# A change to a kernel

A Trainium2 kernel in Tile for eight cores. Each change is traced through the code before it is run; then its result is given, and at the end why.

## The inputs

From the reference program:

~~~python
D_MODEL = 1024
BATCH = 1
SEQ = 2048
DEPTH = 1
GRID_W = 64
CTX_LEN = 256
POOL_GROUPS = 4
POOL_GROUP_DIM = 128
POOL_WIDTH = POOL_GROUPS * POOL_GROUP_DIM
POOL_WINDOWS = (2, 4, 8, 16)
DIFF_HEADS = 4
DIFF_HEAD_DIM = 64
DIFF_WIDTH = DIFF_HEADS * 2 * DIFF_HEAD_DIM
GQA_HEADS = 8
GQA_KV_HEADS = 2
GQA_HEAD_DIM = 64
GQA_GROUP = GQA_HEADS // GQA_KV_HEADS
GQA_WIDTH = GQA_HEADS * GQA_HEAD_DIM
GQA_KV_WIDTH = GQA_KV_HEADS * GQA_HEAD_DIM
N_BRANCHES = 3
BRANCH_WIDTH = 512
IN_SPLITS = (POOL_WIDTH, POOL_WIDTH, DIFF_WIDTH, DIFF_WIDTH, DIFF_WIDTH, DIFF_WIDTH,
             GQA_WIDTH, GQA_KV_WIDTH, GQA_KV_WIDTH, GQA_WIDTH, N_BRANCHES * D_MODEL)
IN_WIDTH = 2 * POOL_WIDTH + 4 * DIFF_WIDTH + 2 * GQA_WIDTH + 2 * GQA_KV_WIDTH + N_BRANCHES * D_MODEL
ROPE_AXIS_DIM = 32
ROPE_BASE = 10000.0
Q_BLOCK = 128
NORM_EPS = 1e-6
kernel_name = "hybrid_pool_diffattn_gqa_diffusion_block"
_first_inputs = setup_float32
_narrow_inputs = setup_float32
~~~

The reference program's inputs, by name, type and shape, before any split over the cores:

~~~text
x: bfloat16 [1, 2048, 1024]
c: bfloat16 [1, 1024]
ctx: bfloat16 [1, 256, 1024]
c_ctx: bfloat16 [1024]
ada_w: bfloat16 [1, 1024, 3072]
ada_b: bfloat16 [1, 3072]
norm_g: bfloat16 [1, 1024]
w_in: bfloat16 [1, 1024, 7424]
pool_w: bfloat16 [1, 4, 128, 128]
pool_scale: bfloat16 [1, 512]
diff_q_norm: bfloat16 [1, 64]
diff_k_norm: bfloat16 [1, 64]
diff_lambda: bfloat16 [1, 4, 64]
diff_subln: bfloat16 [1, 128]
gqa_q_norm: bfloat16 [1, 64]
gqa_k_norm: bfloat16 [1, 64]
w_branch: bfloat16 [1, 3, 512, 1024]
w_out: bfloat16 [1, 1024, 1024]
~~~

## The kernel

This version passes the check below. Parts that the changes do not touch are left out, as marked.

~~~python
import numpy as np
import concourse.bass as bass
from concourse import mybir
from concourse.kernels.custom_comms.operand import get_peer_info
from concourse.libnrt import PhysicalAddress
from concourse.replica_groups import logical_to_physical_core_id
F32 = mybir.dt.float32
BF = mybir.dt.bfloat16
FH = mybir.dt.float16
I32 = mybir.dt.int32
AF = mybir.ActivationFunctionType
OP = mybir.AluOpType
X = mybir.AxisListType.X
GROUPS = [list(range(8))]
EPS = 1e-6
ALL = ("core_a", "core_b", "hbm")
WINDOWS = (2, 4, 8, 16)
VW = 2 * 66 + 4 * 130
V1 = 132
def input_shard_spec():
    return {
        "ctx": (None, ALL, None),
        "ada_w": (None, None, ALL),
        "ada_b": (None, ALL),
    }
def _tables():
# ... lines 27 to 43 left out
    return (np.ascontiguousarray(rope.reshape(8, 128, 256), np.float32),
            np.ascontiguousarray(inv_cnt.reshape(8, 1, 1024), np.float16),
            np.ascontiguousarray(mask.reshape(8, 1, 16), np.float32))
def _route(arm, src, dst):
    base = arm.logical - arm.logical % 8
    a, b = (PhysicalAddress.from_phys(logical_to_physical_core_id(base + r, 0), node_id=0) for r in (src, dst))
    return get_peer_info(a, b)
def kernel(tc, ins, outs):
    nc = tc.nc
    V, A, G, PE, SY = nc.vector, nc.scalar, nc.gpsimd, nc.tensor, nc.sync
# ... lines 54 to 62 left out
    recv = [[nc.dram_tensor(f"recv_rows{q}{h}", [7, 128, 512], BF) for h in range(2)] for q in range(2)]
    from contextlib import ExitStack
    with ExitStack() as es:
        const = es.enter_context(tc.tile_pool(name="const", bufs=1))
        sm = es.enter_context(tc.tile_pool(name="sm", bufs=4))
        wp = es.enter_context(tc.tile_pool(name="wp", bufs=6))
        pB = es.enter_context(tc.tile_pool(name="pB", bufs=3, space=bass.MemoryType.PSUM))
        pA = es.enter_context(tc.tile_pool(name="pA", bufs=1, space=bass.MemoryType.PSUM))
        es.enter_context(tc.manual_schedule(engines={mybir.EngineType.PE}))
        ee = es.enter_context(ExitStack())
        early = ee.enter_context(tc.tile_pool(name="early", bufs=1))
        wk = ee.enter_context(tc.tile_pool(name="wk", bufs=2))
        def two(name="two"):
            return pB.tile([128, 2, 512], F32, name=name, tag="s")
        def bank(name="bank", shape=(128, 512), dt=F32):
            return pB.tile(list(shape), dt, name=name, tag="s")
        cc = const.tile([128, 2, 8], BF, name="cc")
        SY.dma_start(out=cc[:, 0, :], in_=ins["c"][0].rearrange("(p k) -> p k", p=128))
        SY.dma_start(out=cc[:, 1, :], in_=ins["c_ctx"][:].rearrange("(p k) -> p k", p=128))
        aw = wp.tile([128, 8, 384], BF, name="aw", tag="wc")
        SY.dma_start(out=aw[:], in_=ada_w[0].rearrange("(p k) n -> p k n", p=128))
        ab = early.tile([1, 384], BF, name="ab")
        SY.dma_start(out=ab[:], in_=ada_b[:, :])
        xs = early.tile([48, 1024], BF, name="xs")
        SY.dma_start(out=xs[16:48, :], in_=ctx[0])
        pid = nc.sync.partition_id()
        x0 = [const.tile([128, 1024], BF, name=f"x0_{t}") for t in range(2)]
        for t in range(2):
            SY.dma_start(out=x0[t][:], in_=x[0, bass.ds(pid * 256 + t * 128, 128), :])
        SY.dma_start(out=xs[0:8, :], in_=x[0, bass.ds((pid * 256 + 2040) % 2048, 8), :])
        SY.dma_start(out=xs[8:16, :], in_=x[0, bass.ds((pid * 256 + 256) % 2048, 8), :])
        ident = const.tile([128, 128], FH, name="ident")
        SY.dma_start(out=ident[:], in_=id_d[:, :])
        RW = 1664 + 512
        rows = early.tile([1, RW], BF, name="rows")
        G.dma_start(out=rows[:, 0:1024], in_=ins["norm_g"][:, :])
        for i, nm in enumerate(("diff_k_norm", "gqa_k_norm", "diff_q_norm", "gqa_q_norm")):
            G.dma_start(out=rows[:, 1664 + 64 * i:1728 + 64 * i], in_=ins[nm][0:1, :])
        G.dma_start(out=rows[:, 1024:1536], in_=ins["pool_scale"][:, :])
        G.dma_start(out=rows[:, 1536:1664], in_=ins["diff_subln"][:, :])
        G.dma_start(out=rows[:, 1920:2176], in_=ins["diff_lambda"][0:1].rearrange("o a d -> o (a d)"))
        def wchunk(c0, n, after=None):
            if n == 512:
                w = wp.tile([128, 8, 512], BF, name="wc", tag="wc")
            else:
                w = early.tile([128, 8, n], BF, name="wn")
            if n == 512 and c0 >= 4352:
                return w
            if after is not None:
                V.tensor_copy(w[:, 0, 0:1], after)
            SY.dma_start(out=w[:, :, 0:n], in_=w_in[:, :, c0:c0 + n])
            return w
        ones = const.tile([128, 128], FH, name="ones")
        V.memset(ones[:], 1.0)
        v_mine = const.tile([128, 2, VW], BF, name="v_mine")
        vc_mine = const.tile([32, VW], BF, name="vc_mine")
        G.memset(v_mine[:], 1.0)
        G.memset(vc_mine[:], 1.0)
        def rsqrt(ms, shape, tag):
            y = sm.tile(shape, F32, name="rs_y", tag=tag + "y")
            a = sm.tile(shape, F32, name="rs_a", tag=tag + "a")
            V.tensor_single_scalar(a[:].bitcast(I32), ms.bitcast(I32), 1, op=OP.logical_shift_right)
            V.tensor_scalar(out=y[:].bitcast(I32), in0=a[:].bitcast(I32), scalar1=-1.0, scalar2=float(0x5F3759DF), op0=OP.mult, op1=OP.add)
            for _ in range(2):
                V.tensor_mul(out=a[:], in0=y[:], in1=y[:])
                V.scalar_tensor_tensor(out=a[:], in0=a[:], scalar=-0.5, in1=ms, op0=OP.mult, op1=OP.mult)
                V.scalar_tensor_tensor(out=y[:], in0=a[:], scalar=1.5, in1=y[:], op0=OP.add, op1=OP.mult)
            return y
        th = sm.tile([128, 2, 8], F32, name="c_th")
        A.activation(th[:], cc[:], AF.Tanh, scale=0.5)
        V.tensor_scalar(out=th[:], in0=th[:], scalar1=1.0, scalar2=0.5, op0=OP.add, op1=OP.mult)
        cact = const.tile([128, 8, 2], FH, name="cact")
        V.tensor_mul(out=cact[:].rearrange("p k v -> p v k"), in0=th[:], in1=cc[:])
# ... lines 136 to 140 left out
        ada_mine = const.tile([128, 6], F32, name="ada_mine")
        V.tensor_copy(ada_mine[:], adap[:, 0:6])
        ada = const.tile([128, 8, 6], F32, name="ada")
        w_dk = wchunk(1536, 512, after=ada_mine[:, 0:1])
        w_gkv = wchunk(3584, 256)
        rope = early.tile([128, 2, 2, 64], F32, name="rope")
        SY.dma_start(out=rope[:], in_=rope_d[bass.ds(pid, 1), :, :].rearrange("o p (t s d) -> (o p) t s d", t=2, s=2))
# ... lines 148 to 150 left out
        hmask = const.tile([128, 16], F32, name="hmask")
        SY.dma_start(out=hmask[:], in_=mask_d[bass.ds(pid, 1), 0, :].to_broadcast([128, 16]))
        with tc.collective(replica_groups=GROUPS, shared_outs=[ada[:]], sems=1) as cc1:
            inc = cc1.remote_dma_broadcast_einops(ada[:], ada_mine[:], remote_sem=cc1.sems[0], repeat="R p f -> S p R f")
            cc1.wait_inc(cc1.sems[0], inc, acquire=[ada[:]])
        mod = ada[:].rearrange("p r (j v) -> p (r j) v", v=2)
        ss = const.tile([128, 3], F32, name="ss")
        G.memset(ss[:], 1.0)
        xr = ((x0[0], 128), (x0[1], 128), (xs, 48))
        for i, (t_, P) in enumerate(xr):
            sq = wk.tile([128, 1024], BF, name="sq", tag="sq")
# ... lines 162 to 165 left out
        ms = sm.tile([128, 3], F32, name="ms")
        V.tensor_scalar(out=ms[:], in0=ss[:], scalar1=1.0 / 1024, scalar2=EPS, op0=OP.mult, op1=OP.add)
        rs = rsqrt(ms[:], [128, 3], "x")
        xn = []
        for i, (t_, P) in enumerate(xr):
            n_ = early.tile([P, 1024], FH, name=f"xn{i}")
# ... lines 172 to 176 left out
        cols = const.tile([128, 13], F32, name="cols")
# ... lines 178 to 180 left out
        gf = early.tile([128, 4, 64], F32, name="gf")
        dl = early.tile([128, 4, 64], F32, name="dl")
# ... lines 183 to 185 left out
        ra = early.tile([128, 4, 2, 64], FH, name="ra")
        rb = early.tile([128, 4, 2, 64], FH, name="rb")
        gs = early.tile([128, 4, 64], F32, name="gs")
# ... lines 189 to 195 left out
        sc1 = const.tile([128, 2, 8], F32, name="sc1")
        for v in range(2):
            V.scalar_tensor_tensor(out=sc1[:, v, :], in0=mod[:, 8:16, v], scalar=1.0, in1=cols[:, 0:8], op0=OP.add, op1=OP.mult)
        hT = const.tile([128, 8, 304], FH, name="hT")
        for k2 in range(4):
            hp = pB.tile([128, 2, 512], FH, name="hp", tag="s")
# ... lines 202 to 206 left out
            for j in range(2):
# ... lines 208 to 212 left out
                V.tensor_scalar(out=hT[:, k, 272:304], in0=hp[:, j, 272:304], scalar1=sc1[:, 1, k:k + 1], scalar2=mod[:, k, 1:2], op0=OP.mult, op1=OP.add)
        def proj(dst, P, lo, w, n, c0=0):
            for k in range(8):
                PE.matmul(dst, lhsT=hT[:, k, lo:lo + P], rhs=w[:, k, c0:c0 + n], start=(k == 0), stop=(k == 7))
        def rotate(src, P, heads, t, tag):
            nh = sum(n for n, _ in heads)
            raw = wk.tile([128, 640], FH, name="raw", tag="raw")
            sq = wk.tile([128, 640], F32, name="hsq", tag="hsq")
# ... lines 221 to 223 left out
            r = early.tile([128, 640], FH, name="rot", tag=tag)
            t2 = wk.tile([128, 640], FH, name="ht2", tag="ht2")
# ... lines 226 to 240 left out
            return sq, r, t2
        def sums(sq, P, nh, dst):
            V.reduce_sum(dst, sq[:P, 0:nh * 64].rearrange("p (h d) -> p h d", d=64), axis=X)
        kT_mine = const.tile([128, 5, 288], FH, name="kT_mine")
        hk = const.tile([128, 3, 10], F32, name="hk")
# ... lines 246 to 257 left out
        V.tensor_scalar(out=hk[:], in0=hk[:], scalar1=1.0 / 64, scalar2=EPS, op0=OP.mult, op1=OP.add)
        rk = rsqrt(hk[:].rearrange("p a b -> p (a b)"), [128, 30], "k")
        def keys_out():
            kns = []
            for i, (lo, P, t, col) in enumerate(krows):
                kn = wk.tile([128, 640], FH, name="kn", tag="kn")
                V.tensor_mul(out=kn[:P].rearrange("p (h d) -> p h d", d=64), in0=kr[i][:P].rearrange("p (h d) -> p h d", d=64), in1=rk[:P, 10 * i:10 * i + 10, None].to_broadcast([P, 10, 64]))
                kp = bank("kt", (128, 5, 128), FH)
                for b in range(5):
                    PE.transpose(kp[:, b, 0:P], kn[:P, b * 128:(b + 1) * 128], ident[0:P, 0:P])
                A.copy(kT_mine[:, :, col:col + P], kp[:, :, 0:P])
        def values(lo, P, dst):
            p = two("vp")
            proj(p[:P, 0, :], P, lo, w_dv, 512)
            proj(p[:P, 1, 0:128], P, lo, w_gkv, 128, 128)
            A.copy(dst[:, V1:VW].rearrange("p (h d) -> p h d", d=130)[:, :, 0:128], p[:P, 0, :].rearrange("p (h d) -> p h d", d=128))
            A.copy(dst[:, 0:V1].rearrange("p (h d) -> p h d", d=66)[:, :, 0:64], p[:P, 1, 0:128].rearrange("p (h d) -> p h d", d=64))
        qT = const.tile([128, 8, 256], FH, name="qT")
        hq = const.tile([128, 4, 8], F32, name="hq")
        qr = []
        def query_rows(a, w, kind, t):
            p = two("qp")
            proj(p[:, 0, :], 128, t * 128, w, 512)
            sq, r, t2 = rotate(p[:, 0, :], 128, ((8, kind),), t, f"rq{a}{t}")
            sums(sq, 128, 8, hq[:, 2 * a + t, :])
            V.tensor_add(out=r[:, 0:512], in0=r[:, 0:512], in1=t2[:, 0:512])
            qr.append(r)
        query_rows(0, w_dq, 2, 0)
        query_rows(0, w_dq, 2, 1)
        keys_out()
        query_rows(1, w_gq, 3, 0)
        query_rows(1, w_gq, 3, 1)
        values(0, 128, v_mine[:, 0, :])
        values(128, 128, v_mine[:, 1, :])
        values(272, 32, vc_mine[:])
        hqa = hq[:].rearrange("p t h -> p (t h)")
        V.tensor_scalar(out=hqa, in0=hqa, scalar1=1.0 / 64, scalar2=EPS, op0=OP.mult, op1=OP.add)
        rq_ = rsqrt(hqa, [128, 32], "q")
        qns = []
        for a in range(2):
            for t in range(2):
                qn = early.tile([128, 640], FH, name="qn", tag=("rk0", "rk1", "rk2", "qn3")[2 * a + t])[:, 0:512]
# ... lines 300 to 307 left out
        def queries_out():
            for a, t, qn in qns:
                kp = bank("qt", (128, 4, 128), FH)
                for b in range(4):
                    PE.transpose(kp[:, b, :], qn[:, b * 128:(b + 1) * 128], ident[:])
                A.copy(qT[:, 4 * a:4 * a + 4, t * 128:(t + 1) * 128], kp[:])
        kT = const.tile([128, 8, 5, 288], FH, name="kT")
        v_all = const.tile([128, 8, 2, VW], BF, name="v_all")
        vc_all = const.tile([128, 2, VW], BF, name="vc_all")
        with tc.collective(replica_groups=GROUPS, shared_outs=[kT[:], v_all[:], vc_all[:]], sems=3) as c2:
            i0 = c2.remote_dma_broadcast_einops(kT[:].rearrange("p r b t -> p r (b t)"), kT_mine[:].rearrange("p b t -> p (b t)"), remote_sem=c2.sems[0], repeat="R p f -> S p R f")
            i2 = c2.remote_dma_broadcast_einops(v_all[:].rearrange("p r b t -> p r (b t)"), v_mine[:].rearrange("p b t -> p (b t)"), remote_sem=c2.sems[1], repeat="R p f -> S p R f")
            i1 = sum(c2.remote_dma_broadcast_einops(vc_all[:, j, :], vc_mine[16 * j:16 * j + 16, :], remote_sem=c2.sems[2], repeat="R p f -> S (R p) f") for j in range(2))
            c2.wait_inc(c2.sems[0], i0, acquire=[kT[:]])
            c2.wait_inc(c2.sems[1], i2, acquire=[v_all[:]])
            c2.wait_inc(c2.sems[2], i1, acquire=[vc_all[:]])
        kc = const.tile([128, 5, 2, 128], FH, name="kc")
        for b in range(5):
            V.tensor_copy(kc[:, b, :, :].rearrange("p j (r i) -> p j r i", i=16), kT[:, :, b, 256:288].rearrange("p r (j i) -> p j r i", i=16))
        sg = const.tile([128, 12, 256], FH, name="sg")
        tg = const.tile([128, 24, 256], FH, name="tg")
        wcache = {}
        def gate_proj(p, w, hf):
            for j in range(2):
                b = 2 * hf + j
                for k in range(8):
                    PE.matmul(p[:, j * 256:(j + 1) * 256], lhsT=w[:, k, b * 128:(b + 1) * 128], rhs=hT[:, k, 0:256], start=(k == 0), stop=(k == 7))
        w_sg = [wchunk(c0, 512) for c0 in (512, 2560, 3840)]
        icnt = const.tile([128, 4, 256], FH, name="icnt")
        pw = const.tile([128, 4, 128], BF, name="pw")
        def silu_gate(br, hf, pool):
            p = bank("gate")
            gate_proj(p, w_sg[br], hf)
            tt = pool.tile([128, 512], FH, name="gth", tag="gth")
            A.activation(tt[:], p[:], AF.Tanh, scale=0.5)
            V.scalar_tensor_tensor(out=sg[:, br * 4 + 2 * hf:br * 4 + 2 * hf + 2, :].rearrange("p b t -> p (b t)"), in0=tt[:], scalar=1.0, in1=p[:], op0=OP.add, op1=OP.mult)
        def merge_gate(c6, hf):
            c0 = 4352 + 512 * c6
            p = bank("mgate")
            gate_proj(p, wcache[c0], hf)
            A.activation(tg[:, c6 * 4 + 2 * hf:c6 * 4 + 2 * hf + 2, :].rearrange("p b t -> p (b t)"), p[:], AF.Tanh, scale=0.5)
        def load_merge(c6, k2):
            c0 = 4352 + 512 * c6
            if k2 == 0:
                wcache[c0] = wchunk(c0, 512)
            ks = slice(4 * k2, 4 * k2 + 4)
            SY.dma_start(out=wcache[c0][:, ks, :], in_=w_in[:, ks, c0:c0 + 512])
        lp = early.tile([128, 2, 64], F32, name="lp")
        V.tensor_mul(out=lp[:], in0=dl[:, 0::2, :], in1=dl[:, 1::2, :])
        ls = sm.tile([128, 2], F32, name="ls")
        V.reduce_sum(ls[:], lp[:], axis=X)
        A.activation(ls[:], ls[:], AF.Exp)
        nlam = const.tile([128, 1], F32, name="nlam")
        V.scalar_tensor_tensor(out=nlam[:], in0=ls[:, 1:2], scalar=-0.2, in1=ls[:, 0:1], op0=OP.add, op1=OP.subtract)
        silu_gate(0, 0, early)
        silu_gate(0, 1, early)
        silu_gate(1, 0, early)
        silu_gate(1, 1, early)
        queries_out()
        ee.close()
        late = es.enter_context(tc.tile_pool(name="late", bufs=1, reuse_waits="tile"))
        wk = es.enter_context(tc.tile_pool(name="wk2", bufs=2, reuse_waits="tile"))
        ptp = es.enter_context(tc.tile_pool(name="ptp", bufs=3, reuse_waits="tile"))
        ttp = es.enter_context(tc.tile_pool(name="ttp", bufs=6, reuse_waits="tile"))
        gb = const.tile([128, 1024], FH, name="gb")
        def gate_row():
            p = two("gb")
            for j in range(8):
                gd = wk.tile([128, 128], FH, name="gd", tag="gd")
                V.tensor_scalar(out=gd[:], in0=ident[:], scalar1=mod[:, 16 + j, 0:1], scalar2=0.5, op0=OP.mult, op1=OP.mult)
                PE.matmul(p[:, j // 4, (j % 4) * 128:(j % 4 + 1) * 128], lhsT=ones[:], rhs=gd[:], start=True, stop=True)
            A.copy(gb[:], p[:].rearrange("p a t -> p (a t)"))
        pscale = const.tile([128, 4], F32, name="pscale")
        G.tensor_scalar(out=pscale[:], in0=cols[:, 8:12], scalar1=0.5, scalar2=1.0, op0=OP.mult, op1=OP.mult)
        subln = const.tile([128, 1], F32, name="subln")
        G.tensor_scalar(out=subln[:], in0=cols[:, 12:13], scalar1=0.8 * 0.5, scalar2=1.0, op0=OP.mult, op1=OP.mult)
        G.tensor_tensor(out=hT[:, :, 256:272], in0=hT[:, :, 256:272], in1=hmask[:, None, :].to_broadcast([128, 8, 16]), op=OP.mult)
        bT = [const.tile([128, 4, 256], BF, name=f"bT{i}") for i in range(3)]
        pls = {}
        w_pool = wchunk(0, 512)
        SY.dma_start(out=icnt[:], in_=cnt_d[bass.ds(pid, 1), 0, :].to_broadcast([128, 1024]).rearrange("p (g t) -> p g t", g=4))
        SY.dma_start(out=pw[:], in_=ins["pool_w"][0].rearrange("g c d -> c g d"))
        def pool_u2(g2):
            p = two("u")
            for j in range(2):
                g = 2 * g2 + j
                for k in range(8):
                    PE.matmul(p[:, j, 0:272], lhsT=w_pool[:, k, g * 128:(g + 1) * 128], rhs=hT[:, k, 0:272], start=(k == 0), stop=(k == 7))
            for j in range(2):
                pool_u(2 * g2 + j, p[:, j, :])
        def pool_u(g, p):
            win = WINDOWS[g]
            u = wk.tile([128, 272], F32, name="u", tag="u")
            A.copy(u[:, 8:264], p[:, 0:256])
            A.copy(u[:, 0:8], p[:, 256:264])
            A.copy(u[:, 264:272], p[:, 264:272])
            cur, n, s = u, 272, 1
            while s < win:
                nx = late.tile([128, 272], F32, name="ws", tag=f"ws{s.bit_length() % 2}")
                n -= s
                G.tensor_tensor(out=nx[:, 0:n], in0=cur[:, 0:n], in1=cur[:, s:s + n], op=OP.add)
                cur, s = nx, 2 * s
            st = 8 - win // 2
            a_ = late.tile([128, 256], F32, name="pa", tag="pa")
            G.tensor_tensor(out=a_[:], in0=cur[:, st:st + 256], in1=icnt[:, g, :], op=OP.mult)
            pl = late.tile([128, 256], FH, name=f"pl{g}")
            G.tensor_tensor(out=pl[:], in0=a_[:], in1=u[:, 8:264], op=OP.subtract)
            pls[g] = pl
        def pool_mix():
            p2 = two("mix")
            for g in range(4):
                PE.matmul(p2[:, g // 2, (g % 2) * 256:(g % 2 + 1) * 256], lhsT=pw[:, g, :], rhs=pls[g][:], start=True, stop=True)
            for g in range(4):
                V.scalar_tensor_tensor(out=bT[0][:, g, :], in0=p2[:, g // 2, (g % 2) * 256:(g % 2 + 1) * 256], scalar=pscale[:, g:g + 1], in1=sg[:, g, :], op0=OP.mult, op1=OP.mult)
        ysum = late.tile([128, 2, 8, 128], F32, name="ysum")
        wb = {}
        wo = {}
        def load_wo(hf, k2):
            if k2 == 0:
                wo[hf] = wp.tile([128, 8, 512], BF, name="wo", tag="wc")
            ks = slice(4 * k2, 4 * k2 + 4)
            SY.dma_start(out=wo[hf][:, ks, :], in_=w_out[0].rearrange("(k p) n -> p k n", p=128)[:, ks, hf * 512:(hf + 1) * 512])
        def scale_wo(hf, k):
            G.tensor_tensor(out=wo[hf][:, k, :].bitcast(FH), in0=wo[hf][:, k, :], in1=gb[:, hf * 512:(hf + 1) * 512], op=OP.mult)
        def load_wb(i, k2):
            if k2 == 0:
                wb[i] = wp.tile([128, 4, 1024], BF, name=f"wb{i}", tag="wc")
            bs = slice(2 * k2, 2 * k2 + 2)
            SY.dma_start(out=wb[i][:, bs, :], in_=w_branch[0, i].rearrange("(b p) n -> p b n", p=128)[:, bs, :])
        zps = {}
        def branch_mm(i, qt, blocks, part=0):
            if part == 0:
                zps[i, qt] = two("z")
            p = zps[i, qt]
            for m in range(8):
                for c in blocks:
                    PE.matmul(p[:, m // 4, (m % 4) * 128:(m % 4 + 1) * 128], lhsT=wb[i][:, c, m * 128:(m + 1) * 128], rhs=bT[i][:, c, qt * 128:(qt + 1) * 128], start=(part == 0 and m % 4 == 0 and c == blocks[0]), stop=(part != 0 or len(blocks) == 4) and m % 4 == 3 and c == blocks[-1], skip_group_check=True)
        def branch(i, qt, dst=None):
            if (i, qt) not in zps:
                branch_mm(i, qt, (0, 1, 2, 3))
            p = zps.pop((i, qt))
            for mh in range(2):
                t_ = tg[:, i * 8 + mh * 4:i * 8 + mh * 4 + 4, qt * 128:(qt + 1) * 128]
                p3 = p[:, mh, :].rearrange("p (m t) -> p m t", t=128)
                acc = ysum[:, qt, mh * 4:mh * 4 + 4, :]
                if i == 0:
                    V.scalar_tensor_tensor(out=acc, in0=t_, scalar=1.0, in1=p3, op0=OP.add, op1=OP.mult)
                else:
                    z = wk.tile([128, 4, 128], F32, name="z", tag="z")
                    V.scalar_tensor_tensor(out=z[:], in0=t_, scalar=1.0, in1=p3, op0=OP.add, op1=OP.mult)
                    if dst is None:
                        G.tensor_tensor(out=acc, in0=acc, in1=z[:], op=OP.add)
                    else:
                        V.tensor_add(out=dst[:, mh * 4:mh * 4 + 4, :], in0=acc, in1=z[:])
        ys, ress = {}, {}
        def last_branch(qt):
            ys[qt] = late.tile([128, 8, 128], BF, name="y", tag="y")
            if qt == 0:
                branch_mm(2, qt, (0, 1, 2, 3))
            else:
                branch_mm(2, qt, (1, 3), 1)
            branch(2, qt, ys[qt])
        def project_out(qt):
            res = wk.tile([128, 1024], BF, name="res", tag="res")
            for hf in range(2):
                p = bank("res")
                for k in range(8):
                    PE.matmul(p[:], lhsT=ys[qt][:, k, :], rhs=wo[hf][:, k, :].bitcast(FH), start=(k == 0), stop=(k == 7))
                hs = slice(hf * 512, (hf + 1) * 512)
                V.tensor_add(out=res[:, hs], in0=p[:], in1=x0[qt][:, hs])
            ress[qt] = res
        def send(qt):
            rq, res = recv[qt], ress[qt]
            out4 = out[0].rearrange("(r q p) (h n) -> q h r p n", q=2, p=128, h=2)[qt]
            with tc.collective(replica_groups=GROUPS, shared_outs=[rq[0][:], rq[1][:]], sems=2, alternate_barrier_sems=True) as c3:
                for arm in tc.SwitchCoreId([mybir.EngineType.Pool], n=128):
                    rank = arm.logical % 8
                    if rank == 0:
                        total = sum(_route(arm, r, 0).peer_dma_mask.bit_count() for r in range(1, 8))
                        c3.wait_entry_barrier(synchronizes=[rq[0][:], rq[1][:]])
                        for hf in range(2):
                            c3.wait_inc(c3.sems[hf], total, acquire=[rq[hf][:]])
                            G.dma_start(out=out4[hf, 1:8], in_=rq[hf][:])
                    else:
                        to = _route(arm, rank, 0)
                        for hf in range(2):
                            c3.remote_dma(rq[hf][rank - 1], res[:, hf * 512:(hf + 1) * 512], remote_sem=c3.sems[hf], pid=to.peer_pid, routing_id=to.peer_routing_id, dma_engine_mask=to.peer_dma_mask)
            SY.dma_start(out=out[0, qt * 128:(qt + 1) * 128, :], in_=res[:])
        units = [(qt, blk) for qt in range(2) for blk in range(8)]
        mxs, nmx, pts, avs = {}, {}, {}, {}
        ofs, onq = {}, {}
        def S(i):
            u, g = divmod(i, 5)
            qt, blk = units[u]
            kb = min(blk, 4)
            n = 512 if g < 4 else 256
            if g == 0:
                mxs[u] = sm.tile([128, 2, 5], F32, name="mx", tag="mx")
            s = two("sc")
            for m in range(2):
                r = slice(64 * m, 64 * m + 64)
                rhs = kT[r, 2 * g:2 * g + 2, kb, 0:256] if g < 4 else kc[r, kb, :, :]
                PE.matmul(s[:, m, 0:n], lhsT=qT[r, blk, qt * 128:(qt + 1) * 128], rhs=rhs, start=True, stop=True)
            V.reduce_max(mxs[u][:, :, g:g + 1], s[:, :, 0:n], axis=X)
            if g == 4:
                nmx[u] = sm.tile([128, 2], F32, name="nmx", tag="nmx")
                V.tensor_reduce(out=nmx[u][:], in_=mxs.pop(u)[:], axis=X, op=OP.max, negate=True)
        def P(i):
            u, g = divmod(i, 5)
            qt, blk = units[u]
            kb = min(blk, 4)
            n = 512 if g < 4 else 256
            st = two("st")
            for m in range(2):
                r = slice(64 * m, 64 * m + 64)
                rhs = kT[r, 2 * g:2 * g + 2, kb, 0:256] if g < 4 else kc[r, kb, :, :]
                PE.matmul(st[:, m, 0:n], lhsT=qT[r, blk, qt * 128:(qt + 1) * 128], rhs=rhs, start=True, stop=True)
            pt = ptp.tile([128, 1024], BF, name="pt", tag="pt")
            for m in range(2):
                A.activation(pt[:, m * n:(m + 1) * n], st[:, m, 0:n], AF.Exp, bias=nmx[u][:, m:m + 1])
            tt = ttp.tile([128, 8, 128], BF, name="tt", tag="tt")
            if i == 0:
                V.memset(kT_mine[0:1, 0, 0:1], 0.0)
                V.tensor_copy(v_mine[0:1, 0, 0:1], kT_mine[0:1, 0, 0:1])
                V.tensor_copy(vc_mine[0:1, 0:1], v_mine[0:1, 0, 0:1])
                V.tensor_tensor(out=tt[0:1, 0, 0:1], in0=vc_mine[0:1, 0:1], in1=v_all[0:1, 0, 0, 0:1], op=OP.add)
# ... lines 534 to 536 left out
        def AV(i):
# ... lines 538 to 540 left out
            if g == 0:
                avs[u] = pA.tile([128, 2, 512], F32, name="av", tag="av")
# ... lines 543 to 552 left out
        def post0(u):
            blk = units[u][1]
            w = 129 if blk < 4 else 65
            av2 = wk.tile([128, 2, 2, 129], F32, name="av2", tag="av2")
            A.copy(av2[:, :, :, 0:w], avs.pop(u)[:, :, 0:258].rearrange("p a (m e) -> p a m e", m=2)[:, :, :, 0:w])
            av = wk.tile([128, 2, 129], F32, name="avh", tag="avh")
            G.tensor_tensor(out=av[:, :, 0:w], in0=av2[:, 0, :, 0:w], in1=av2[:, 1, :, 0:w], op=OP.add)
            pst[u] = av
        def post1(u):
            blk = units[u][1]
            w = 129 if blk < 4 else 65
            av = pst[u]
            r_ = sm.tile([128, 2], F32, name="r_", tag="r_")
            V.reciprocal(r_[:], av[:, :, w - 1])
            if blk < 4:
                V.tensor_mul(out=r_[:, 1:2], in0=r_[:, 1:2], in1=nlam[:])
            pst[u] = av, r_
        def post2(u):
            qt, blk = units[u]
            av, r_ = pst.pop(u)
            if blk < 4:
                if blk == 0:
                    ofs[qt] = (late.tile([128, 4, 128], F32, name="o", tag="o"), late.tile([128, 4, 128], F32, name="osq", tag="osq"))
                o, sq = ofs[qt]
                t2 = wk.tile([128, 128], F32, name="ot2", tag="ot2")
# ... lines 578 to 581 left out
            else:
                if blk == 4:
                    onq[2, qt] = wk.tile([128, 512], FH, name="on", tag="on")
# ... lines 585 to 588 left out
        def subnorm(qt):
            o, sq = ofs[qt]
            ms = sm.tile([128, 4], F32, name="oms", tag="oms")
            V.reduce_sum(ms[:], sq[:], axis=X)
            V.tensor_scalar(out=ms[:], in0=ms[:], scalar1=1.0 / 128, scalar2=EPS, op0=OP.mult, op1=OP.add)
            rs = rsqrt(ms[:], [128, 4], "o")
            on = wk.tile([128, 512], FH, name="on", tag="on")
            for h in range(4):
                G.tensor_scalar(out=on[:, h * 128:(h + 1) * 128], in0=o[:, h, :], scalar1=rs[:, h:h + 1], scalar2=1.0, op0=OP.mult, op1=OP.mult)
            onq[1, qt] = on
        def flip(br, qt, blocks):
            n = len(blocks)
            op_ = bank("op", (128, n, 128), FH)
            for i, c in enumerate(blocks):
                PE.transpose(op_[:, i, :], onq[br, qt][:, c * 128:(c + 1) * 128], ident[:])
            d = 1 if n == 4 else 2
            s0 = slice(blocks[0], blocks[0] + (n - 1) * d + 1, d)
            g0 = slice(br * 4 + blocks[0], br * 4 + blocks[0] + (n - 1) * d + 1, d)
            V.scalar_tensor_tensor(out=bT[br][:, s0, qt * 128:(qt + 1) * 128], in0=op_[:], scalar=(subln[:] if br == 1 else 0.5), in1=sg[:, g0, qt * 128:(qt + 1) * 128], op0=OP.mult, op1=OP.mult)
        LEAD, D = 7, 4
        plan = {}
        def at(step, f, *a):
            plan.setdefault(step, []).append((f, a))
        for f, a in ((load_merge, 0), (load_merge, 1)):
            f(a, 0)
            f(a, 1)
        for n, f, a in ((0, load_wb, 0), (3, load_merge, 2), (7, load_merge, 3), (11, load_wb, 1), (18, load_merge, 4), (24, load_merge, 5), (33, load_wb, 2), (39, load_wo, 0), (45, load_wo, 1)):
            at(n, f, a, 0)
            at(n + 2, f, a, 1)
        fill = [(silu_gate, 2, 0, late), (silu_gate, 2, 1, late), (pool_u2, 0), (pool_u2, 1), (gate_row,)]
        fill += [(merge_gate, c6, hf) for c6 in (0, 1) for hf in range(2)]
        fill += [(pool_mix,), (branch, 0, 0), (branch, 0, 1)]
        fill += [(merge_gate, c6, hf) for c6 in (2, 3, 4, 5) for hf in range(2)]
        fill += [(branch, 1, 0), (last_branch, 0), (project_out, 0)]
        steps = [0, 1, 2, 3] + [9 + 3 * i for i in range(len(fill))]
        for u in range(16):
            e = 5 * u + 4 + LEAD + D
            at(e, post0, u)
            at(e + 1, post1, u)
            at(e + 2, post2, u)
        for qt in range(2):
# ... lines 630 to 639 left out
        for k in range(16):
            at(48 + k, scale_wo, k // 8, k % 8)
        e = 40 + 19 + LEAD + D
        at(e + 10, branch, 1, 1)
        e = 79 + LEAD + D
        at(e - 1, branch_mm, 2, 1, (0, 2))
        at(e + 4, send, 0)
        at(e + 5, last_branch, 1)
        at(e + 8, project_out, 1)
        at(e + 9, send, 1)
        with tc.manual_schedule(engines={mybir.EngineType.Activation, mybir.EngineType.DVE}):
            for i in range(max(plan) + 1):
                t = i - LEAD
# ... lines 653 to 663 left out
~~~

## The check

Each version is built for the chip and then run in the instruction-level simulator with its race detector on. The run must end, and the outputs must be finite and agree with the reference within bounds. A version can fail by a data race, a semaphore race, a deadlock, NaN or inf, wrong values, a read of memory that it has not written, or a refusal by the build. The simulator fills memory that was never written with NaN and refuses most reads of bytes that still belong to an earlier tile. Tile gives a tile its slot at its first write; tiles of one tag take their slots in the order in which the code first writes them, while other ready work may be reordered; a deadlock over slots is found when the kernel is built. The race detector takes semaphore waits and drains, with what follows from them, as order. Queue order serves between TensorE's matmuls and transposes, except in the row-tile case below; on another engine it does not order a compute instruction's write after an earlier compute instruction's read, whatever the distance. It also counts as data races, when nothing orders them, two engines on one PSUM bank and 32-partition quadrant, reads included; two matmuls from different row tiles of one tiling mode into one bank and quadrant; and two Pool instructions in which different Q7 cores both read or both write the same 16 partitions, the cores being counted from each operand's start partition. A wait on an engine's compute instruction covers its earlier compute instructions. Most reads of SBUF or PSUM bytes last written under another tensor's name are refused, padding included.

## Change 1, to the kernel above

~~~diff
--- before.py
+++ after.py
@@ -66,10 +66,10 @@
         const = es.enter_context(tc.tile_pool(name="const", bufs=1))
         sm = es.enter_context(tc.tile_pool(name="sm", bufs=4))
         wp = es.enter_context(tc.tile_pool(name="wp", bufs=6))
-        pB = es.enter_context(tc.tile_pool(name="pB", bufs=3, space=bass.MemoryType.PSUM))
         pA = es.enter_context(tc.tile_pool(name="pA", bufs=1, space=bass.MemoryType.PSUM))
         es.enter_context(tc.manual_schedule(engines={mybir.EngineType.PE}))
         ee = es.enter_context(ExitStack())
+        pB = ee.enter_context(tc.tile_pool(name="pB", bufs=3, space=bass.MemoryType.PSUM))
         early = ee.enter_context(tc.tile_pool(name="early", bufs=1))
         wk = ee.enter_context(tc.tile_pool(name="wk", bufs=2))
         def two(name="two"):
@@ -284,12 +284,12 @@
             qr.append(r)
         query_rows(0, w_dq, 2, 0)
         query_rows(0, w_dq, 2, 1)
+        values(0, 128, v_mine[:, 0, :])
+        values(128, 128, v_mine[:, 1, :])
+        values(272, 32, vc_mine[:])
         keys_out()
         query_rows(1, w_gq, 3, 0)
         query_rows(1, w_gq, 3, 1)
-        values(0, 128, v_mine[:, 0, :])
-        values(128, 128, v_mine[:, 1, :])
-        values(272, 32, vc_mine[:])
         hqa = hq[:].rearrange("p t h -> p (t h)")
         V.tensor_scalar(out=hqa, in0=hqa, scalar1=1.0 / 64, scalar2=EPS, op0=OP.mult, op1=OP.add)
         rq_ = rsqrt(hqa, [128, 32], "q")
@@ -327,25 +327,31 @@
         sg = const.tile([128, 12, 256], FH, name="sg")
         tg = const.tile([128, 24, 256], FH, name="tg")
         wcache = {}
-        def gate_proj(p, w, hf):
-            for j in range(2):
-                b = 2 * hf + j
-                for k in range(8):
-                    PE.matmul(p[:, j * 256:(j + 1) * 256], lhsT=w[:, k, b * 128:(b + 1) * 128], rhs=hT[:, k, 0:256], start=(k == 0), stop=(k == 7))
+        def fbank(name="f", shape=(128, 512), dt=F32):
+            return pF.tile(list(shape), dt, name=name, tag="f")
+        fb = {}
+        def gate_proj(key, w, hf, j):
+            if j == 0:
+                fb[key] = fbank("gate")
+            p = fb[key]
+            b = 2 * hf + j
+            for k in range(8):
+                PE.matmul(p[:, j * 256:(j + 1) * 256], lhsT=w[:, k, b * 128:(b + 1) * 128], rhs=hT[:, k, 0:256], start=(k == 0), stop=(k == 7))
+            return fb.pop(key) if j else None
         w_sg = [wchunk(c0, 512) for c0 in (512, 2560, 3840)]
         icnt = const.tile([128, 4, 256], FH, name="icnt")
         pw = const.tile([128, 4, 128], BF, name="pw")
-        def silu_gate(br, hf, pool):
-            p = bank("gate")
-            gate_proj(p, w_sg[br], hf)
+        def silu_gate(br, hf, j, pool):
+            p = gate_proj("silu", w_sg[br], hf, j)
+            if p is None:
+                return
             tt = pool.tile([128, 512], FH, name="gth", tag="gth")
             A.activation(tt[:], p[:], AF.Tanh, scale=0.5)
             V.scalar_tensor_tensor(out=sg[:, br * 4 + 2 * hf:br * 4 + 2 * hf + 2, :].rearrange("p b t -> p (b t)"), in0=tt[:], scalar=1.0, in1=p[:], op0=OP.add, op1=OP.mult)
-        def merge_gate(c6, hf):
-            c0 = 4352 + 512 * c6
-            p = bank("mgate")
-            gate_proj(p, wcache[c0], hf)
-            A.activation(tg[:, c6 * 4 + 2 * hf:c6 * 4 + 2 * hf + 2, :].rearrange("p b t -> p (b t)"), p[:], AF.Tanh, scale=0.5)
+        def merge_gate(c6, hf, j):
+            p = gate_proj("merge", wcache[4352 + 512 * c6], hf, j)
+            if p is not None:
+                A.activation(tg[:, c6 * 4 + 2 * hf:c6 * 4 + 2 * hf + 2, :].rearrange("p b t -> p (b t)"), p[:], AF.Tanh, scale=0.5)
         def load_merge(c6, k2):
             c0 = 4352 + 512 * c6
             if k2 == 0:
@@ -359,24 +365,30 @@
         A.activation(ls[:], ls[:], AF.Exp)
         nlam = const.tile([128, 1], F32, name="nlam")
         V.scalar_tensor_tensor(out=nlam[:], in0=ls[:, 1:2], scalar=-0.2, in1=ls[:, 0:1], op0=OP.add, op1=OP.subtract)
-        silu_gate(0, 0, early)
-        silu_gate(0, 1, early)
-        silu_gate(1, 0, early)
-        silu_gate(1, 1, early)
+        pF = pB
+        def fbank(name="f"):
+            return bank(name)
+        silu_gate(0, 0, 0, early)
+        silu_gate(0, 0, 1, early)
         queries_out()
         ee.close()
+        pS = es.enter_context(tc.tile_pool(name="pS", bufs=5, space=bass.MemoryType.PSUM, reuse_waits="tile"))
+        pF = es.enter_context(tc.tile_pool(name="pF", bufs=1, space=bass.MemoryType.PSUM, reuse_waits="tile"))
+        def fbank(name="f", shape=(128, 512), dt=F32):
+            return pF.tile(list(shape), dt, name=name, tag="f")
+        def sbank(name, shape=(128, 512), dt=F32):
+            return pS.tile(list(shape), dt, name=name, tag="s")
         late = es.enter_context(tc.tile_pool(name="late", bufs=1, reuse_waits="tile"))
         wk = es.enter_context(tc.tile_pool(name="wk2", bufs=2, reuse_waits="tile"))
         ptp = es.enter_context(tc.tile_pool(name="ptp", bufs=3, reuse_waits="tile"))
         ttp = es.enter_context(tc.tile_pool(name="ttp", bufs=6, reuse_waits="tile"))
         gb = const.tile([128, 1024], FH, name="gb")
-        def gate_row():
-            p = two("gb")
-            for j in range(8):
-                gd = wk.tile([128, 128], FH, name="gd", tag="gd")
-                V.tensor_scalar(out=gd[:], in0=ident[:], scalar1=mod[:, 16 + j, 0:1], scalar2=0.5, op0=OP.mult, op1=OP.mult)
-                PE.matmul(p[:, j // 4, (j % 4) * 128:(j % 4 + 1) * 128], lhsT=ones[:], rhs=gd[:], start=True, stop=True)
-            A.copy(gb[:], p[:].rearrange("p a t -> p (a t)"))
+        def gate_row(h):
+            gd = late.tile([128, 4, 128], FH, name="gd", tag="gth")
+            V.tensor_tensor(out=gd[:], in0=ident[:, None, :].to_broadcast([128, 4, 128]), in1=mod[:, 16 + 4 * h:20 + 4 * h, 0:1].to_broadcast([128, 4, 128]), op=OP.mult)
+            p = fbank("gb")
+            PE.matmul(p[:], lhsT=ones[:], rhs=gd[:].rearrange("p j t -> p (j t)"), start=True, stop=True)
+            A.activation(gb[:, h * 512:(h + 1) * 512], p[:], AF.Copy, scale=0.5)
         pscale = const.tile([128, 4], F32, name="pscale")
         G.tensor_scalar(out=pscale[:], in0=cols[:, 8:12], scalar1=0.5, scalar2=1.0, op0=OP.mult, op1=OP.mult)
         subln = const.tile([128, 1], F32, name="subln")
@@ -387,15 +399,10 @@
         w_pool = wchunk(0, 512)
         SY.dma_start(out=icnt[:], in_=cnt_d[bass.ds(pid, 1), 0, :].to_broadcast([128, 1024]).rearrange("p (g t) -> p g t", g=4))
         SY.dma_start(out=pw[:], in_=ins["pool_w"][0].rearrange("g c d -> c g d"))
-        def pool_u2(g2):
-            p = two("u")
-            for j in range(2):
-                g = 2 * g2 + j
-                for k in range(8):
-                    PE.matmul(p[:, j, 0:272], lhsT=w_pool[:, k, g * 128:(g + 1) * 128], rhs=hT[:, k, 0:272], start=(k == 0), stop=(k == 7))
-            for j in range(2):
-                pool_u(2 * g2 + j, p[:, j, :])
-        def pool_u(g, p):
+        def pool_u(g):
+            p = fbank("u")
+            for k in range(8):
+                PE.matmul(p[:, 0:272], lhsT=w_pool[:, k, g * 128:(g + 1) * 128], rhs=hT[:, k, 0:272], start=(k == 0), stop=(k == 7))
             win = WINDOWS[g]
             u = wk.tile([128, 272], F32, name="u", tag="u")
             A.copy(u[:, 8:264], p[:, 0:256])
@@ -413,12 +420,13 @@
             pl = late.tile([128, 256], FH, name=f"pl{g}")
             G.tensor_tensor(out=pl[:], in0=a_[:], in1=u[:, 8:264], op=OP.subtract)
             pls[g] = pl
-        def pool_mix():
-            p2 = two("mix")
-            for g in range(4):
-                PE.matmul(p2[:, g // 2, (g % 2) * 256:(g % 2 + 1) * 256], lhsT=pw[:, g, :], rhs=pls[g][:], start=True, stop=True)
-            for g in range(4):
-                V.scalar_tensor_tensor(out=bT[0][:, g, :], in0=p2[:, g // 2, (g % 2) * 256:(g % 2 + 1) * 256], scalar=pscale[:, g:g + 1], in1=sg[:, g, :], op0=OP.mult, op1=OP.mult)
+        def pool_mix(g2):
+            p2 = fbank("mix")
+            for j in range(2):
+                PE.matmul(p2[:, j * 256:(j + 1) * 256], lhsT=pw[:, 2 * g2 + j, :], rhs=pls[2 * g2 + j][:], start=True, stop=True)
+            for j in range(2):
+                g = 2 * g2 + j
+                V.scalar_tensor_tensor(out=bT[0][:, g, :], in0=p2[:, j * 256:(j + 1) * 256], scalar=pscale[:, g:g + 1], in1=sg[:, g, :], op0=OP.mult, op1=OP.mult)
         ysum = late.tile([128, 2, 8, 128], F32, name="ysum")
         wb = {}
         wo = {}
@@ -435,64 +443,69 @@
             bs = slice(2 * k2, 2 * k2 + 2)
             SY.dma_start(out=wb[i][:, bs, :], in_=w_branch[0, i].rearrange("(b p) n -> p b n", p=128)[:, bs, :])
         zps = {}
-        def branch_mm(i, qt, blocks, part=0):
+        def branch_mm(i, qt, mh, blocks, part, alloc):
             if part == 0:
-                zps[i, qt] = two("z")
-            p = zps[i, qt]
-            for m in range(8):
+                zps[i, qt, mh] = alloc("z")
+            p = zps[i, qt, mh]
+            for m in range(4):
                 for c in blocks:
-                    PE.matmul(p[:, m // 4, (m % 4) * 128:(m % 4 + 1) * 128], lhsT=wb[i][:, c, m * 128:(m + 1) * 128], rhs=bT[i][:, c, qt * 128:(qt + 1) * 128], start=(part == 0 and m % 4 == 0 and c == blocks[0]), stop=(part != 0 or len(blocks) == 4) and m % 4 == 3 and c == blocks[-1], skip_group_check=True)
-        def branch(i, qt, dst=None):
-            if (i, qt) not in zps:
-                branch_mm(i, qt, (0, 1, 2, 3))
-            p = zps.pop((i, qt))
-            for mh in range(2):
-                t_ = tg[:, i * 8 + mh * 4:i * 8 + mh * 4 + 4, qt * 128:(qt + 1) * 128]
-                p3 = p[:, mh, :].rearrange("p (m t) -> p m t", t=128)
-                acc = ysum[:, qt, mh * 4:mh * 4 + 4, :]
-                if i == 0:
-                    V.scalar_tensor_tensor(out=acc, in0=t_, scalar=1.0, in1=p3, op0=OP.add, op1=OP.mult)
+                    PE.matmul(p[:, m * 128:(m + 1) * 128], lhsT=wb[i][:, c, (4 * mh + m) * 128:(4 * mh + m + 1) * 128], rhs=bT[i][:, c, qt * 128:(qt + 1) * 128], start=(part == 0 and m == 0 and c == blocks[0]), stop=(part != 0 or len(blocks) == 4) and m == 3 and c == blocks[-1], skip_group_check=True)
+        def branch_out(i, qt, mh, dst=None):
+            p3 = zps.pop((i, qt, mh))[:].rearrange("p (m t) -> p m t", t=128)
+            t_ = tg[:, i * 8 + mh * 4:i * 8 + mh * 4 + 4, qt * 128:(qt + 1) * 128]
+            acc = ysum[:, qt, mh * 4:mh * 4 + 4, :]
+            if i == 0:
+                V.scalar_tensor_tensor(out=acc, in0=t_, scalar=1.0, in1=p3, op0=OP.add, op1=OP.mult)
+            else:
+                z = wk.tile([128, 4, 128], F32, name="z", tag="z")
+                V.scalar_tensor_tensor(out=z[:], in0=t_, scalar=1.0, in1=p3, op0=OP.add, op1=OP.mult)
+                if dst is None:
+                    G.tensor_tensor(out=acc, in0=acc, in1=z[:], op=OP.add)
                 else:
-                    z = wk.tile([128, 4, 128], F32, name="z", tag="z")
-                    V.scalar_tensor_tensor(out=z[:], in0=t_, scalar=1.0, in1=p3, op0=OP.add, op1=OP.mult)
-                    if dst is None:
-                        G.tensor_tensor(out=acc, in0=acc, in1=z[:], op=OP.add)
-                    else:
-                        V.tensor_add(out=dst[:, mh * 4:mh * 4 + 4, :], in0=acc, in1=z[:])
+                    V.tensor_add(out=dst[:, mh * 4:mh * 4 + 4, :], in0=acc, in1=z[:])
+        def branch(i, qt, mh):
+            branch_mm(i, qt, mh, (0, 1, 2, 3), 0, fbank)
+            branch_out(i, qt, mh)
         ys, ress = {}, {}
-        def last_branch(qt):
-            ys[qt] = late.tile([128, 8, 128], BF, name="y", tag="y")
-            if qt == 0:
-                branch_mm(2, qt, (0, 1, 2, 3))
+        def last_branch(qt, mh, parts=False):
+            if mh == 0:
+                ys[qt] = late.tile([128, 8, 128], BF, name="y", tag="y")
+            if parts:
+                branch_mm(2, qt, mh, (1, 3), 1, None)
             else:
-                branch_mm(2, qt, (1, 3), 1)
-            branch(2, qt, ys[qt])
-        def project_out(qt):
-            res = wk.tile([128, 1024], BF, name="res", tag="res")
-            for hf in range(2):
-                p = bank("res")
-                for k in range(8):
-                    PE.matmul(p[:], lhsT=ys[qt][:, k, :], rhs=wo[hf][:, k, :].bitcast(FH), start=(k == 0), stop=(k == 7))
+                branch_mm(2, qt, mh, (0, 1, 2, 3), 0, fbank)
+            branch_out(2, qt, mh, ys[qt])
+        rps = {}
+        def project_out(qt, hf, ks, alloc):
+            if hf == 0 and ks[0] == 0:
+                ress[qt] = wk.tile([128, 1024], BF, name="res", tag="res")
+            if ks[0] == 0:
+                rps[qt] = alloc("res")
+            p = rps[qt]
+            for k in ks:
+                PE.matmul(p[:], lhsT=ys[qt][:, k, :], rhs=wo[hf][:, k, :].bitcast(FH), start=(k == 0), stop=(k == 7))
+            if ks[-1] == 7:
                 hs = slice(hf * 512, (hf + 1) * 512)
-                V.tensor_add(out=res[:, hs], in0=p[:], in1=x0[qt][:, hs])
-            ress[qt] = res
-        def send(qt):
+                V.tensor_add(out=ress[qt][:, hs], in0=p[:], in1=x0[qt][:, hs])
+        def send(qt, hfs):
             rq, res = recv[qt], ress[qt]
             out4 = out[0].rearrange("(r q p) (h n) -> q h r p n", q=2, p=128, h=2)[qt]
-            with tc.collective(replica_groups=GROUPS, shared_outs=[rq[0][:], rq[1][:]], sems=2, alternate_barrier_sems=True) as c3:
+            dsts = [rq[hf][:] for hf in hfs]
+            with tc.collective(replica_groups=GROUPS, shared_outs=dsts, sems=len(hfs), alternate_barrier_sems=True) as c3:
                 for arm in tc.SwitchCoreId([mybir.EngineType.Pool], n=128):
                     rank = arm.logical % 8
                     if rank == 0:
                         total = sum(_route(arm, r, 0).peer_dma_mask.bit_count() for r in range(1, 8))
-                        c3.wait_entry_barrier(synchronizes=[rq[0][:], rq[1][:]])
-                        for hf in range(2):
-                            c3.wait_inc(c3.sems[hf], total, acquire=[rq[hf][:]])
+                        c3.wait_entry_barrier(synchronizes=dsts)
+                        for i, hf in enumerate(hfs):
+                            c3.wait_inc(c3.sems[i], total, acquire=[rq[hf][:]])
                             G.dma_start(out=out4[hf, 1:8], in_=rq[hf][:])
                     else:
                         to = _route(arm, rank, 0)
-                        for hf in range(2):
-                            c3.remote_dma(rq[hf][rank - 1], res[:, hf * 512:(hf + 1) * 512], remote_sem=c3.sems[hf], pid=to.peer_pid, routing_id=to.peer_routing_id, dma_engine_mask=to.peer_dma_mask)
-            SY.dma_start(out=out[0, qt * 128:(qt + 1) * 128, :], in_=res[:])
+                        for i, hf in enumerate(hfs):
+                            c3.remote_dma(rq[hf][rank - 1], res[:, hf * 512:(hf + 1) * 512], remote_sem=c3.sems[i], pid=to.peer_pid, routing_id=to.peer_routing_id, dma_engine_mask=to.peer_dma_mask)
+            if 1 in hfs:
+                SY.dma_start(out=out[0, qt * 128:(qt + 1) * 128, :], in_=res[:])
         units = [(qt, blk) for qt in range(2) for blk in range(8)]
         mxs, nmx, pts, avs = {}, {}, {}, {}
         ofs, onq = {}, {}
@@ -503,12 +516,13 @@
             n = 512 if g < 4 else 256
             if g == 0:
                 mxs[u] = sm.tile([128, 2, 5], F32, name="mx", tag="mx")
-            s = two("sc")
+            s = [sbank("sc") for m in range(2)]
             for m in range(2):
                 r = slice(64 * m, 64 * m + 64)
                 rhs = kT[r, 2 * g:2 * g + 2, kb, 0:256] if g < 4 else kc[r, kb, :, :]
-                PE.matmul(s[:, m, 0:n], lhsT=qT[r, blk, qt * 128:(qt + 1) * 128], rhs=rhs, start=True, stop=True)
-            V.reduce_max(mxs[u][:, :, g:g + 1], s[:, :, 0:n], axis=X)
+                PE.matmul(s[m][:, 0:n], lhsT=qT[r, blk, qt * 128:(qt + 1) * 128], rhs=rhs, start=True, stop=True)
+            for m in range(2):
+                V.reduce_max(mxs[u][:, m, g:g + 1], s[m][:, 0:n], axis=X)
             if g == 4:
                 nmx[u] = sm.tile([128, 2], F32, name="nmx", tag="nmx")
                 V.tensor_reduce(out=nmx[u][:], in_=mxs.pop(u)[:], axis=X, op=OP.max, negate=True)
@@ -517,14 +531,14 @@
             qt, blk = units[u]
             kb = min(blk, 4)
             n = 512 if g < 4 else 256
-            st = two("st")
+            st = [sbank("st") for m in range(2)]
             for m in range(2):
                 r = slice(64 * m, 64 * m + 64)
                 rhs = kT[r, 2 * g:2 * g + 2, kb, 0:256] if g < 4 else kc[r, kb, :, :]
-                PE.matmul(st[:, m, 0:n], lhsT=qT[r, blk, qt * 128:(qt + 1) * 128], rhs=rhs, start=True, stop=True)
+                PE.matmul(st[m][:, 0:n], lhsT=qT[r, blk, qt * 128:(qt + 1) * 128], rhs=rhs, start=True, stop=True)
             pt = ptp.tile([128, 1024], BF, name="pt", tag="pt")
             for m in range(2):
-                A.activation(pt[:, m * n:(m + 1) * n], st[:, m, 0:n], AF.Exp, bias=nmx[u][:, m:m + 1])
+                A.activation(pt[:, m * n:(m + 1) * n], st[m][:, 0:n], AF.Exp, bias=nmx[u][:, m:m + 1])
             tt = ttp.tile([128, 8, 128], BF, name="tt", tag="tt")
             if i == 0:
                 V.memset(kT_mine[0:1, 0, 0:1], 0.0)
@@ -598,7 +612,7 @@
             onq[1, qt] = on
         def flip(br, qt, blocks):
             n = len(blocks)
-            op_ = bank("op", (128, n, 128), FH)
+            op_ = sbank("op", (128, n, 128), FH)
             for i, c in enumerate(blocks):
                 PE.transpose(op_[:, i, :], onq[br, qt][:, c * 128:(c + 1) * 128], ident[:])
             d = 1 if n == 4 else 2
@@ -612,15 +626,17 @@
         for f, a in ((load_merge, 0), (load_merge, 1)):
             f(a, 0)
             f(a, 1)
-        for n, f, a in ((0, load_wb, 0), (3, load_merge, 2), (7, load_merge, 3), (11, load_wb, 1), (18, load_merge, 4), (24, load_merge, 5), (33, load_wb, 2), (39, load_wo, 0), (45, load_wo, 1)):
-            at(n, f, a, 0)
-            at(n + 2, f, a, 1)
-        fill = [(silu_gate, 2, 0, late), (silu_gate, 2, 1, late), (pool_u2, 0), (pool_u2, 1), (gate_row,)]
-        fill += [(merge_gate, c6, hf) for c6 in (0, 1) for hf in range(2)]
-        fill += [(pool_mix,), (branch, 0, 0), (branch, 0, 1)]
-        fill += [(merge_gate, c6, hf) for c6 in (2, 3, 4, 5) for hf in range(2)]
-        fill += [(branch, 1, 0), (last_branch, 0), (project_out, 0)]
-        steps = [0, 1, 2, 3] + [9 + 3 * i for i in range(len(fill))]
+        fill = [(silu_gate, br, hf, j, late) for br in range(3) for hf in range(2) for j in range(2)][2:]
+        fill += [(pool_u, g) for g in range(4)] + [(gate_row, 0), (gate_row, 1)]
+        fill += [(merge_gate, c6, hf, j) for c6 in (0, 1) for hf in range(2) for j in range(2)]
+        fill += [(pool_mix, 0), (pool_mix, 1)] + [(branch, 0, qt, mh) for qt in range(2) for mh in range(2)]
+        fill += [(merge_gate, c6, hf, j) for c6 in (2, 3, 4, 5) for hf in range(2) for j in range(2)]
+        fill += [(branch, 1, 0, mh) for mh in range(2)] + [(last_branch, 0, mh) for mh in range(2)]
+        fill += [(project_out, 0, hf, ks, fbank) for hf in range(2) for ks in ((0, 1, 2, 3), (4, 5, 6, 7))]
+        steps = [i if i < 8 else 8 + (i - 8) * 3 // 2 for i in range(len(fill))]
+        for k, f, a in ((1, load_wb, 0), (5, load_merge, 2), (9, load_merge, 3), (13, load_wb, 1), (19, load_merge, 4), (23, load_merge, 5), (29, load_wb, 2), (33, load_wo, 0), (37, load_wo, 1)):
+            at(steps[k] + 1, f, a, 0)
+            at(steps[k] + 2, f, a, 1)
         for u in range(16):
             e = 5 * u + 4 + LEAD + D
             at(e, post0, u)
@@ -640,13 +656,18 @@
         for k in range(16):
             at(48 + k, scale_wo, k // 8, k % 8)
         e = 40 + 19 + LEAD + D
-        at(e + 10, branch, 1, 1)
+        at(e + 10, branch, 1, 1, 0)
+        at(e + 11, branch, 1, 1, 1)
         e = 79 + LEAD + D
-        at(e - 1, branch_mm, 2, 1, (0, 2))
-        at(e + 4, send, 0)
-        at(e + 5, last_branch, 1)
-        at(e + 8, project_out, 1)
-        at(e + 9, send, 1)
+        for mh in range(2):
+            at(e - 1, branch_mm, 2, 1, mh, (0, 2), 0, sbank)
+        at(e + 4, send, 0, (0, 1))
+        at(e + 5, last_branch, 1, 0, True)
+        at(e + 5, last_branch, 1, 1, True)
+        at(e + 8, project_out, 1, 0, range(8), sbank)
+        at(e + 8, send, 1, (0,))
+        at(e + 9, project_out, 1, 1, range(8), sbank)
+        at(e + 9, send, 1, (1,))
         with tc.manual_schedule(engines={mybir.EngineType.Activation, mybir.EngineType.DVE}):
             for i in range(max(plan) + 1):
                 t = i - LEAD
~~~

### Trace

1. Hunks in order.
 - Pools: `pB` (3 slots of 2 banks) moves into `ee`, opened after `pA`.
 - `values` x3 move ahead of `keys_out()`.
 - `gate_proj` is split per `j`, with the open tile kept in `fb[key]`; `silu_gate` and `merge_gate` take `j`.
 - `fbank` goes first to `pB`, then to `pF` (1 slot, tag "f"). `pS` (5 slots, tag "s") serves `sbank`.
 - `gate_row(h)` is one matmul of 512 columns; `gd` moves to `late` tag "gth"; the 0.5 moves into `AF.Copy`.
 - `pool_u`, `pool_mix`, `branch_mm`, `branch_out`, `last_branch` and `project_out` become one bank each.
 - `send(qt, hfs)`: three collectives instead of two.
 - `S`, `P`, `flip` use `sbank`. `fill` has new items and steps; loads are tied to `steps[k]`.

2. PSUM space. Before `ee.close()`: `pA` 2 banks + `pB` 3*2 = 8. After it: 2 + 5 + 1 = 8. The largest `pS` tile is [128,512] F32 = 2048 bytes, one bank; `op` in FH is 1024 bytes, padded to a bank. `pB` opens last in PSUM and closes with `ee`, so the nesting is kept.

3. Names. `gate_proj` calls `fbank` through the closure. The second `def fbank(name="f")` returns `bank(name)` from `pB` for `silu_gate(0,0,0/1,early)`; the third definition stands before any planned item. Only `name` is passed in every `fbank` call. The printed uses of `two` and `bank` all run before `ee.close()`. The left-out lines of `AV`, `post2` and the plan loop cannot be inspected.

4. Moved `values`. They read `w_dv`, `w_gkv` and `hT`. No line between `query_rows(0, w_dq, 2, 1)` and the old place defines `w_dv`, so it exists already. `keys_out` reads `kr`, `rk`, `ident`, none written by `values`. The weight tiles get slots where `wchunk` writes them, which did not move. The `pB` tiles of this stretch follow PE order, each released by its ACT reads.

5. Does the one `pF` slot deadlock with a half-open gate? Count `fill`: silu 12-2 = 10 (i=0..9), pool_u 10..13, gate_row 14..15, merge 16..23, pool_mix 24..25, branch 0 26..29, merge 30..45, branch 1 46..47, last_branch 48..49, project_out 50..53. Steps: i=8 gives 8, i=10 gives 11, i=30 gives 41, i=45 gives 8+55 = 63, i=46 gives 65, i=50..53 give 71, 72, 74, 75. The open pairs (gate `j`=0/1; project_out ks 0-3/4-7) are neighbours in `fill`, so no other fill item comes between. The other `fbank` users are `branch(1,1,0)` and `branch(1,1,1)` at 70+10 = 80 and 81, after 75. At most one "f" tile is open at any point of the program.

6. `wp` slots (6, tag "wc"). Before the loop the live tiles are sg0, sg1, sg2, pool, m0, m1: exactly six. wb0 comes at steps[1]+1 = 2, after sg0's last read (i=1). m2 comes at steps[5]+1 = 6, after sg1 (i=5). m3 follows i=9 (sg2), wb1 i=13 (pool), m4 i=19 (m0), m5 i=23 (m1), wb2 i=29 (wb0), wo0 i=33 (m2), wo1 i=37 (m3). Each load finds one tile finished in program order.

7. Are the loads in time? wo0 is at steps 46, 47 (steps[33] = 45), and its scaling at 48..55. wo1 is at 52, 53 (steps[37] = 51), scaled at 56..63, read from 71. `gb` is written at 17, 18. wb2 is at 40, 41 and read at 68. Every dictionary entry exists before its use. `branch(0,...)` at 35..39 follows tg blocks 0..7 (merge ends at i=23, step 30) and pool_mix at 32, 33.

8. `pS` occupancy. `S` takes 2, read in the same call by the two `reduce_max`; `P` takes 2, read by the two Exp. At step 89 `branch_mm(2,1,mh,(0,2),0,sbank)` holds 2 until 95. With LEAD 7 the last `P` is at 86. Flips need one slot beside them, and project_out takes its banks at 98 and 99. Five slots suffice.

9. Row tiles. `S` and `P` put partitions 0-63 and 64-127 (different row tiles) in different tiles, hence different banks. With five slots and pairs, a bank changes row tile between trips: slots 0,1 / 2,3 / 4,0. Can the matmul for m=1 in slot 0 race the earlier one for m=0? Its slot is reused only after the DVE or ACT read of the old tile, and that read waited on the old matmul. The chain through the reader orders the two, so PE queue order is not needed.

10. Accumulation bits. The Trainium skill's PSUM page says that a `first_mm` matmul clears bits, not data, over the whole bank, on the quadrants that it writes. Gate `j`=1 and `pool_mix` `j`=1 start when `j`=0's group is complete, so its data stays. `branch_mm` starts only at m=0 with the first block; m=1..3 find clear bits and overwrite, then add. Part 1 (blocks 1,3) adds onto the same bank. project_out starts at k=0 only. These sums are right.

11. `gate_row`. `gd[p,j,t] = ident[p,t]*mod[p,16+4h+j,0]`; all-ones lhsT sums over p, giving mod at channel t of block j: the same row as before, halved by `scale=0.5`. ACTIVATE computes func(scale*in+bias), by the ScalarE page, so Copy with a scale is legal. `gd` is 1024 bytes, the size of `tt` in tag "gth", and fully written before PE reads it. The mixed FH/F32 product has the form of the one in `keys_out`.

12. `reduce_max` writes `mxs[u][:, m, g:g+1]`, [128,1] from [128,n]; after g=4 all 10 columns are written before the `negate` reduce. For g=4 only 0:256 is written and read.

13. `pB` to `pS`/`pF`: both have `reuse_waits="tile"`; the last `pB` tiles end in ACT or DVE reads (`A.copy(qT...)`, the silu stt), all earlier in the program.

14. `send`. qt=1, hf=0 uses `recv[1][0]`, one sem; hf=1 uses `recv[1][1]`, one sem; the index `i` matches `sems=len(hfs)`. `res[:,0:512]` is written by DVE before send (0,); the second half is a disjoint range. `out` rows of the own core go out whole when `1 in hfs`, after both halves are written. Rank 0 writes r=1..7, disjoint from r=0.

15. Can the third collective's entry signal meet the first's wait, as barrier semaphores alternate between two? Under the usual two-semaphore scheme a core reaches the third only past the second, which needs the peers to have passed the first. Whether ready signals can run ahead is not visible, and the Trainium skill does not say. No printed line shows such a race; a residual risk stays.

16. Weighing: slots, loads and PSUM rules match by count. The riskiest new PSUM access is the changing row tile per `pS` bank, closed by `V.reduce_max(mxs[u][:, m, g:g+1], s[m][:, 0:n], axis=X)` and the Exp reads. If it fails, the likeliest place is the third collective's barrier. The forecast is a pass.

Verdict before the run: it passes the check (chance of passing: 77 in 100).

### Result

The version passed the check.

## Why change 1 passed

A near version deadlocked:

~~~text
concourse.bass_interp.DeadlockException: Deadlock detected!
Tile op_2754 (needed by I-2755, InstMatmult from kernel.py::617) is waiting for a slot of tag 'f' of pool 'pF' (bufs=1); all of that tag's slots are held by gate_2712.
If the tiles on a line above must be live at the same time, raise bufs= for their tag or give some of them another tag.
Core 0, ins I-2756, InstMatmult from kernel.py::617 deadlocked waiting for instruction I-2755, InstMatmult from kernel.py::617 to start in instruction I-2756
Core 0, ins I-2757, InstTensorScalarPtr from kernel.py::621 deadlocked waiting for instruction I-2755, InstMatmult from kernel.py::617 to complete in instruction I-2757
[cut]
~~~

From that version to this one:

~~~diff
--- before.py
+++ after.py
@@ -613,5 +613,5 @@
         def flip(br, qt, blocks):
             n = len(blocks)
-            op_ = fbank("op", (128, n, 128), FH)
+            op_ = sbank("op", (128, n, 128), FH)
             for i, c in enumerate(blocks):
                 PE.transpose(op_[:, i, :], onq[br, qt][:, c * 128:(c + 1) * 128], ident[:])
~~~

The most fragile spot is `pF` with `bufs=1`. `gate_proj` now opens its tile at `j == 0` and leaves it in `fb[key]` until a later step runs `j == 1`; `project_out` does the same with `rps` across its two `ks` halves. Throughout that gap the only slot of tag "f" is taken. The code rule: any other tile of that tag placed in the gap waits for a release that comes only after the second half.

PE is under `manual_schedule`, so the second half cannot overtake. Here every other user of tag "f" stands either as an item of `fill` that opens and reads its tile within one step, outside those pairs, or at steps 80 and 81, after the last fill item at 75. `flip`, planned apart from `fill`, takes its tile from `pS`: `op_ = sbank("op", (128, n, 128), FH)`.

The near version differs in that one line, with `fbank`. Its message says that `op_2754` waits for tag 'f' of `pF`, all held by `gate_2712`: the transpose waits for the slot, and the gate's second half likely stands behind the transpose on PE. Which gate call it was the message does not name. With `sbank` the transpose needs one of five `pS` slots, each freed by its reader.

The trace in hindsight. The forecast was right. Step 5 decided it: it asked whether the single "f" slot deadlocks on a half-open gate, and listed the `fbank` users; step 8 put the flips in `pS`. The 54 fill items and the steps quoted in step 5 recount correctly (63 for i=45, 75 for i=53). One number in step 7 is wrong: wo1 is first read at step 74 (i=52), and 71 is the first read of wo0; since both are after the scaling at 56..63, its conclusion stands. Step 8 rested on left-out lines for when the flips run and for the loop that makes the last `P` fall at 86; step 15 rested on a guess about the barrier scheme. The pass settles both doubts in the build and the simulator: five `pS` slots are enough, and the third collective raised no reported race. It settles nothing about the chip.

To carry over. When a change splits a matmul group over several planned steps and leaves its tile open in a one-slot PSUM pool, list every other user of that tag and check that none is issued between the halves, including calls planned outside the main list.
